# A change to a kernel

A Trainium2 kernel in raw Bass. Each change is traced through the code before it is run; then its result is given, and at the end why.

## The inputs

From the reference program:

~~~python
D_MODEL = 1024
BATCH = 1
SEQ = 1024
DEPTH = 1
SB_HEAD_DIM = 64
SB_WIDTH = D_MODEL // 4
SB_HEADS = SB_WIDTH // SB_HEAD_DIM
SB_BLOCK = 128
DN_HEAD_DIM = 128
DN_WIDTH = D_MODEL // 2
DN_HEADS = DN_WIDTH // DN_HEAD_DIM
DN_CONV = 4
DN_CHUNK = 64
HG_VAL_DIM = 64
HG_KEY_DIM = 64
HG_WIDTH = D_MODEL // 4
HG_HEADS = HG_WIDTH // HG_VAL_DIM
HG_KEY_WIDTH = HG_HEADS * HG_KEY_DIM
HG_CHUNK = 16
D_MIX = SB_WIDTH + DN_WIDTH + HG_WIDTH
SPLIT_SIZES = (SB_WIDTH, SB_WIDTH, SB_WIDTH,
               3 * DN_WIDTH, DN_WIDTH, DN_HEADS, DN_HEADS,
               HG_KEY_WIDTH, HG_KEY_WIDTH, HG_WIDTH, HG_WIDTH)
D_IN_PROJ = sum(SPLIT_SIZES)
D_FF = -(-8 * D_MODEL // (3 * 256)) * 256
EPS = 1e-6
kernel_name = "hybrid_sb_gdn_hgrn2_trunk"
_drawn_inputs = setup_inputs
def setup_inputs(seed: int = 0) -> dict:
    key = jax.random.key(seed)
    ks = jax.random.split(key, 20)
    f32 = jnp.float32
    def gain(k, shape):
        return 1.0 + 0.02 * jax.random.normal(k, shape, f32)
    dt = jnp.exp(jax.random.uniform(ks[6], (DEPTH, DN_HEADS), f32, math.log(1e-3), math.log(1e-1)))
    return {
        "x": jax.random.normal(ks[0], (BATCH, SEQ, D_MODEL), f32),
        "norm1": gain(ks[1], (DEPTH, D_MODEL)),
        "w_in": jax.random.normal(ks[2], (DEPTH, D_MODEL, D_IN_PROJ), f32) * D_MODEL ** -0.5,
        "sb_gain": gain(ks[3], (DEPTH, SB_HEAD_DIM)),
        "dn_conv": jax.random.normal(ks[4], (DEPTH, DN_CONV, 3 * DN_WIDTH), f32) * DN_CONV ** -0.5,
        "dn_a_log": jnp.log(jax.random.uniform(ks[5], (DEPTH, DN_HEADS), f32, 1.0, 16.0)),
        "dn_dt_bias": dt + jnp.log(-jnp.expm1(-dt)),
        "dn_gain": gain(ks[7], (DEPTH, DN_HEAD_DIM)),
        "hg_lb_logits": 0.1 * jax.random.normal(ks[8], (DEPTH, HG_KEY_WIDTH), f32),
        "hg_gain": gain(ks[9], (DEPTH, HG_VAL_DIM)),
        "w_out": jax.random.normal(ks[10], (DEPTH, D_MIX, D_MODEL), f32) * D_MIX ** -0.5,
        "norm2": gain(ks[11], (DEPTH, D_MODEL)),
        "w_gate": jax.random.normal(ks[12], (DEPTH, D_MODEL, D_FF), f32) * D_MODEL ** -0.5,
        "w_up": jax.random.normal(ks[13], (DEPTH, D_MODEL, D_FF), f32) * D_MODEL ** -0.5,
        "w_down": jax.random.normal(ks[14], (DEPTH, D_FF, D_MODEL), f32) * D_FF ** -0.5,
        "final_norm": gain(ks[15], (D_MODEL,)),
    }
def setup_inputs(seed=0):
    import zlib
    import numpy as np
    out = dict(_drawn_inputs(seed))
    spreads = {}
    factors = {'norm1': 3.024,
     'sb_gain': 5.097,
     'dn_gain': 7.365,
     'hg_gain': 8.0,
     'norm2': 4.456,
     'final_norm': 2.861}
    for name, (base, spread) in spreads.items():
        noise = np.random.default_rng([zlib.crc32(name.encode()), seed]).standard_normal(out[name].shape)
        drawn = base * np.exp(spread * noise) if base else spread * noise
        out[name] = __import__('jax').numpy.asarray(drawn.astype(out[name].dtype))
    for name, factor in factors.items():
        out[name] = (out[name] * factor).astype(out[name].dtype)
    return out
~~~

## The kernel

This version passes the check below. Parts that the changes do not touch are left out, as marked.

~~~python
import concourse.bass as bass
from concourse import mybir
from contextlib import ExitStack
F32 = mybir.dt.float32
F32R = mybir.dt.float32r
BF16 = mybir.dt.bfloat16
I32 = mybir.dt.int32
ALU = mybir.AluOpType
ACT = mybir.ActivationFunctionType
AX = mybir.AxisListType
ds = bass.ds
P = 128
HALF = 512
EPS = 1e-6
LEVELS = 7
def trunk_program(nc, a, out):
    T, D = a["x"].shape[1:]
    F = a["w_gate"].shape[2]
    NT, KT, NF = T // P, D // P, F // P
    SBH = 4
    SBD = a["sb_gain"].shape[1]
    DNH = a["dn_a_log"].shape[1]
    HGD = a["hg_gain"].shape[1]
    SBW, DNW, HGW = SBH * SBD, DNH * P, D // 4
    NC = 3 * DNW // P
    C_DN = 3 * SBW
    C_Z = C_DN + 3 * DNW
    C_AB = C_Z + DNW
    C_HQ = C_AB + 2 * DNH
    C_HF, C_HI, C_HG = C_HQ + HGW, C_HQ + 2 * HGW, C_HQ + 3 * HGW
    def tile_of(kind, j, first, per_pass, at):
        return kind, first + j * P, per_pass * P, at + j * P
    Z_AT, G_AT, I_AT = 2 * DNW, 3 * DNW, 3 * DNW + HGW
    Q_AT, K_AT, HQ_AT, HF_AT, HK_AT = 0, DNH, 2 * DNH, 2 * DNH + 2, 2 * DNH + 4
# ... lines 35 to 41 stand in the diff
    W_FF = W_OUT + 2 * KT
    SB_AT = 3 * DNW + 2 * HGW
    TM = SB_AT + SBW
    UNITS = []
    for hp in range(2):
        for q in range(NT):
            for at in range(0, (q + 1) * P, HALF):
                for hh in range(2):
                    UNITS.append((hp, q, hh, at, min((q + 1) * P - at, HALF)))
    assert len(UNITS) == NH
    KINDS = [SLOTS[k // 2 % NS][0] for k in range(NH)]
    CONV = [kind == "conv" for kind in KINDS]
    GATED = [kind in ("conv", "swish", "swish_chan") for kind in KINDS]
    BY_DVE = [kind in ("swish", "swish_chan") for kind in KINDS]
    CHANNEL = [(NC // 2) * (k // 2 // NS) + (SLOTS[k // 2 % NS][1] - C_DN) // P if CONV[k] else -1 for k in range(NH)]
    IS_Q = [0 <= ch < DNH for ch in CHANNEL]
    IS_K = [DNH <= ch < 2 * DNH for ch in CHANNEL]
    IS_F = [kind == "chan" for kind in KINDS]
    TURNED = [kind in ("conv", "swish", "plain", "gate") for kind in KINDS]
    TOKM = [t and not q for t, q in zip(TURNED, IS_Q)]
    WHOLE = [not t for t in TURNED]
    ENDS = [hh == 1 and at + n == (q + 1) * P for hp, q, hh, at, n in UNITS]
    def before(items, k):
        return sum(1 for u in items[:max(k, 0)] if u)
    ntok, nend = before(TOKM, NH), before(ENDS, NH)
    tm_dram = nc.dram_tensor("projected_tm", [T, TM], F32, kind="Internal").ap()
    cm_dram = nc.dram_tensor("projected_cm", [HK_AT + 2, P, T], F32, kind="Internal").ap()
    gc_dram = nc.dram_tensor("decay_rows", [NT * DNH, P], F32, kind="Internal").ap()
# ... lines 70 to 76 left out
    with ExitStack() as ctx:
        sems = {}
# ... lines 79 to 82 left out
        act_h = sb("act_h", [P, KT, T], F32R)
        act_l = sb("act_l", [P, KT, T], F32R)
        w_h = sb("w_h", [P, 2, KT, P], F32R)
        w_l = sb("w_l", [P, 2, KT, P], F32R)
        with nc.sbuf_tensor("ff_wide", [P, 4, T], F32) as ff_wide:
            pass
        ff_h = sb("ff_h", [P, 2, T], F32R)
        ff_l = sb("ff_l", [P, 2, T], F32R)
# ... lines 91 to 115 left out
        AREA = 25600
        with nc.sbuf_tensor("below", [P, 10 * D], F32), nc.sbuf_tensor("turns", [P, 3, 2, 4, HALF], F32R) as turns:
            pass
# ... lines 119 to 124 stand in the diff
                    n *= s
                v = area[:, at[0]:at[0] + n]
                at[0] += n
                assert at[0] <= AREA, (at[0] / 256)
                if len(shape) == 2:
                    v = v.rearrange("p (a b) -> p a b", b=shape[1])
# ... lines 131 to 143 stand in the diff
            v = carve(2 * 4, HALF).rearrange("p (z k) c -> p z k c", z=2)
            return turns[:, n, 0], turns[:, n, 1], v[:, 1], v
        T2, T3, T4 = (high_low(n) for n in range(3))
        w_diff = carve(4, P)
        raw_2 = carve(2 * KT, P).rearrange("p (f k) c -> p f k c", f=2)
        tmp_2 = carve(HALF)
        tmp_0, tmp_1 = gain_row[:, 0:HALF], gain_row[:, HALF:]
        xn_2 = ff_wide[:, 0:2, :]
        junk_2 = T4[3][:, :, :, T - P - HALF:].rearrange("p z k c -> p (z k) c")
        T1 = (act_h[:, 0:4, HALF:], act_l[:, 0:4, HALF:], ff_wide[:, 2:4, :].rearrange("p f (k c) -> p (f k) c", c=HALF))
        lo_cols, hi_cols = slice(0, HALF), slice(HALF, T)
        MOVING = {"p1": (act_h[:, 0:4, lo_cols], act_l[:, 0:4, lo_cols]), "p2": (act_h[:, 4:8, lo_cols], act_l[:, 4:8, lo_cols]),
                  "p3": (act_h[:, 4:8, hi_cols], act_l[:, 4:8, hi_cols]), "p4": T4[0:2], "p5": T1[0:2], "p6": T2[0:2], "p7": T3[0:2]}
        last_h, last_l = (v.rearrange("p k c -> p (k c)").rearrange("p (f c) -> p f c", c=T) for v in T2[0:2])
# ... lines 158 to 164 stand in the diff
        keep, take, att, wt = (carve(2, HALF) for _ in range(4))
        rem = carve(2, T + 1)
        cv = carve(2, HALF)
        cs = carve(2, HALF)
        cact = carve(2, HALF)
        tm_stage = carve(2, 4, P)
        ab_t = cv[:, :, :].rearrange("p a b -> p (a b)")
        cw_rows = carve(P)
# ... lines 173 to 195 stand in the diff
        gate = carve(DNW + HGW)
        mix = carve(D)
        junk_dn = carve(DNH, P)
        junk_hg = carve(4, 64)
        banks = [ctx.enter_context(nc.psum_tensor(f"banks{i}", [P, 2, HALF], F32)) for i in range(4)]
# ... lines 201 to 206 left out
        for name in ("z_done", "keep_ready", "take_ready", "left_ready", "a_ready", "a_turned", "wt_ready", "av_done", "o_evac",
                     "mix_evac0", "mix_evac1", "conv_step", "conv_done", "sg_ready", "act_ready",
                     "tm_turned", "tm_ready", "tm_stored0", "tm_stored1", "cm_stored", "act_stored0", "act_stored1", "hk_stored0", "hk_stored1",
# ... lines 210 to 213 left out
        for name in """rows_loaded gains_loaded o_stored0 o_stored1 gr_loaded pa_loaded pb_loaded kt_loaded0 kt_loaded1 qt_loaded hin_loaded0 hin_loaded1
                gc_stored zeroed decay_dve decay_act decay_sums pre_act pre_dve
                x_done t_turned t_whole d_done ks_done qs_done h_p vn_done mt_done o_done su_done kdt_done hs_done kk_done kq_done ho_done m_turned
                f_ln hg_sq hg_r t_copied kdt vn act_high eb kde h_el dn_sq dn_r egr span
                r xy tt hs_new f_log h_b h_sc e_sub e_cut act_low s_new h_qe m at0 dn_t fin_dn fin_hg fin_sb
                qd at vb gated h_dl t_init qb kdc h_ke kd
# ... lines 220 to 232 left out
        def split_high(e, w, b, used=True):
            e.wait_ge(sems[f"w_loaded{b}"], 8 * (w - b) + 16)
            if used:
# ... lines 236 to 240 left out
        def dense_part(e, w, b, th, dst, first, last):
            if first == 0:
                e.wait_ge(sems["wl_ready"], w + 1)
            cols = slice(th * HALF, (th + 1) * HALF)
# ... lines 245 to 385 left out
        def first_act(e):
            for m, (w, th) in enumerate(FIRST_ORDER):
# ... lines 388 to 392 left out
                if w == W_AB:
                    e.activation(ab_t[0:8, th * HALF:(th + 1) * HALF], first_bank(m)[0:8, :], ACT.Copy).then_inc(sems["dense_evac"], 1)
# ... lines 395 to 467 left out
        def before_mixer_act(e):
            e.wait_ge(sems["q_sq"], before(IS_Q, NH))
            e.wait_ge(sems["k_sq"], before(IS_K, NH))
# ... lines 471 to 477 left out
        def before_mixer_dve(e):
            e.wait_ge(sems["q_sq"], before(IS_Q, NH))
            e.wait_ge(sems["decay_act"], 7)
            e.wait_ge(sems["pre_act"], 5)
            e.tensor_scalar(eps_q[:, :, :], ssq_qk[:, 0], EPS, P * EPS, ALU.add, ALU.mult).then_inc(sems["pre_dve"], 1)
            e.tensor_tensor(d_all[:, :, :], d_all[:, :, :], beta[:, :, :], ALU.mult).then_inc(sems["pre_dve"], 1)
            e.tensor_tensor(vbs[:, :, :], rk[:, :, :], beta[:, :, :], ALU.mult).then_inc(sems["pre_dve"], 1)
            e.wait_ge(sems["pre_dve"], 2)
            e.scalar_tensor_tensor(out=neg_d[:, :, :], in0=d_all[:, :, :], scalar=-1.0, in1=eg[:, :, :],
                                   op0=ALU.mult, op1=ALU.mult).then_inc(sems["pre_dve"], 1)
            e.wait_ge(sems["pre_dve"], 4)
# ... lines 489 to 498 left out
        def mix_free(e, k, th):
            last = k - 2 + th if k == NH else k - 2
            if last < 0:
                e.wait_ge(sems["dense_evac"], 2 * W_P1 - 1 + th)
            elif BY_DVE[last]:
                e.wait_ge(sems["act_ready"], before(GATED, last + 1))
            else:
                own = sum(1 for n in range(last % 2, last + 1, 2) if not BY_DVE[n])
                e.wait_ge(sems[f"mix_evac{last % 2}"], own)
        def mix_taken(e, k):
            e.wait_ge(sems[f"mix_evac{k % 2}"], sum(1 for n in range(k % 2, k + 1, 2) if not BY_DVE[n]))
# ... lines 510 to 515 stand in the diff
                reach(e, "act_ready", before(GATED, k + 1))
                e.dma_start(cm_dram[at, :, (k % 2) * HALF:(k % 2 + 1) * HALF], cact[:, k % 2, :]).then_inc(sems[f"act_stored{k % 2}"], 16)
            def store_forget(k):
                mix_taken(e, k)
                e.dma_start(cm_dram[HK_AT + k // 2 // NS, :, (k % 2) * HALF:(k % 2 + 1) * HALF], cs[:, k % 2, :]).then_inc(sems[f"hk_stored{k % 2}"], 16)
            def store_chan(k):
                s = k // 2
                i, at = s // NS, SLOTS[s % NS][3]
                if GATED[k]:
                    reach(e, "act_ready", before(GATED, k + 1))
# ... lines 526 to 528 left out
                e.dma_start(cm_dram[at + i:at + i + 1, :, :].rearrange("a p t -> p (a t)"),
                            raw[:, s % 2, 3:3 + T]).then_inc(sems["cm_stored"], 16)
            def store_tok(k):
                i, (kind, col, per, at) = k // 2 // NS, SLOTS[k // 2 % NS]
                at = (CHANNEL[k] - DNH) * P if kind == "conv" else per * i + at
                reach(e, "tm_ready", before(TOKM, k + 1))
                e.dma_start(tm_dram[(k % 2) * HALF:(k % 2 + 1) * HALF, at:at + P]
                            .rearrange("(j p) c -> p j c", p=P), tm_stage[:, k % 2]).then_inc(sems[f"tm_stored{k % 2}"], 16)
# ... lines 537 to 539 left out
                reach(e, "o_evac", u + 1)
                e.dma_start(tm_dram[q * P:(q + 1) * P, SB_AT + hp * P:SB_AT + (hp + 1) * P],
                            o_stage[:, u % 2]).then_inc(sems[f"o_stored{u % 2}"], 16)
# ... lines 543 to 548 stand in the diff
                    store_forget(k - 2)
                if 2 <= k < NH + 2 and WHOLE[k - 2] and k % 2 == 1:
                    store_chan(k - 2)
                if 4 <= k < NH + 4 and TOKM[k - 4]:
# ... lines 553 to 557 left out
        def mix_pe(e):
            e.wait_ge(sems["small_ready"], 6)
            e.wait_ge(sems["decay_dve"], 8)
            def scores(k):
                reach(e, "take_ready", k)
# ... lines 563 to 571 left out
                mm.then_inc(sems["z_done"], 1)
            def turn_weights(k):
# ... lines 574 to 578 left out
                mm.then_inc(sems["a_turned"], 1)
            def weigh(k):
# ... lines 581 to 590 left out
                mm.then_inc(sems["av_done"], 1)
            def turn(k):
                reach(e, "tm_ready", before(TOKM, k))
                reach(e, "q_sq", before(IS_Q, k))
                if GATED[k]:
                    reach(e, "act_ready", before(GATED, k + 1))
                    src = cact[:, k % 2, :]
                else:
                    mix_taken(e, k)
                    src = raw[:, k // 2 % 2, 3 + (k % 2) * HALF:3 + (k % 2 + 1) * HALF]
# ... lines 601 to 615 left out
        def mix_act(e):
# ... lines 617 to 637 left out
            def sticks(k):
                n = UNITS[k][4]
                reach(e, "z_done", k // 2 + 1)
# ... lines 641 to 643 left out
                e.activation(take[:, k % 2, 0:n], Z[k % 2][:, 0:n], ACT.Sigmoid, scale=SBD ** -0.5).then_inc(sems["take_ready"], 1)
            def weights(k):
                n = UNITS[k][4]
                reach(e, "a_turned", k + 1)
                reach(e, "av_done", k - 1)
                e.activation(wt[:, k % 2, 0:n], AT[k % 2][:, 0:n], ACT.Copy).then_inc(sems["wt_ready"], 1)
            def conv_gate(k):
                reach(e, "conv_done", before(CONV, k + 1))
                reach(e, "act_ready", before(GATED, k - 1))
                forgotten(k)
                e.activation(cs[:, k % 2, :], cv[:, k % 2, :], ACT.Sigmoid).then_inc(sems["sg_ready"], 1)
            def query_squares(k):
                reach(e, "tm_turned", before(TURNED, k + 1))
                reach(e, "q_sq", before(IS_Q, k))
# ... lines 658 to 661 left out
            def key_squares(k):
                reach(e, "tm_ready", before(TOKM, k + 1))
                reach(e, "q_sq", before(IS_Q, k))
                reach(e, "k_sq", before(IS_K, k))
# ... lines 666 to 678 left out
            for k in range(NH + 5):
# ... lines 680 to 687 left out
                if 1 <= k <= NH and CONV[k - 1]:
                    conv_gate(k - 1)
                if 3 <= k < NH + 3 and IS_Q[k - 3]:
                    query_squares(k - 3)
                if 4 <= k < NH + 4 and IS_K[k - 4]:
# ... lines 693 to 698 stand in the diff
                e.wait_ge(sems[f"tm_stored{half}"], 16 * (ntok // 2))
                e.wait_ge(sems[f"o_stored{half}"], 16 * (nend // 2))
                e.wait_ge(sems[f"act_stored{half}"], 16 * ((before(IS_Q, NH) + before(IS_K, NH)) // 2))
                e.wait_ge(sems[f"hk_stored{half}"], 16 * (before(IS_F, NH) // 2))
            e.wait_ge(sems["gc_stored"], 16)
            e.wait_ge(sems["q_sq"], before(IS_Q, NH))
            e.wait_ge(sems["k_sq"], before(IS_K, NH))
            e.wait_ge(sems["o_sq"], nend)
            e.wait_ge(sems["av_done"], NH)
        def mix_pool(e):
            def left_after(k):
                hp, q, hh, at, n = UNITS[k]
                reach(e, "left_ready", k + 1)
                reach(e, "take_ready", k + 1)
                reach(e, "a_turned", k - 1)
# ... lines 714 to 718 left out
        def mix_dve(e):
# ... lines 720 to 728 left out
            def convolve(k):
                s = k // 2
                n = before(CONV, k)
                ch = CHANNEL[k]
                at = (k % 2) * HALF
                mix_taken(e, k)
                reach(e, "sg_ready", before(GATED, k - 1))
                reach(e, "act_ready", before(GATED, k - 1))
                e.tensor_scalar(cv[:, k % 2], raw[:, s % 2, at + 3:at + 3 + HALF], cw[:, 3, ch:ch + 1], None, ALU.mult).then_inc(sems["conv_step"], 1)
                for tap in range(2, -1, -1):
                    e.wait_ge(sems["conv_step"], 3 * n + 3 - tap)
                    ins = e.scalar_tensor_tensor(out=cv[:, k % 2], in0=raw[:, s % 2, at + tap:at + tap + HALF],
                                                 scalar=cw[:, tap, ch:ch + 1], in1=cv[:, k % 2], op0=ALU.mult, op1=ALU.add)
                    ins.then_inc(sems["conv_step" if tap else "conv_done"], 1)
            def gated(k):
                s, kind = k // 2, KINDS[k]
                reach(e, "sg_ready", before(GATED, k + 1))
                dst = cact[:, k % 2, :]
                if kind == "swish_chan":
                    reach(e, "cm_stored", 16 * (before(WHOLE, 2 * (s - 1)) // 2))
                    reach(e, "tm_turned", before(TURNED, 2 * (s - 1)))
                    dst = raw[:, s % 2, 3 + (k % 2) * HALF:3 + (k % 2 + 1) * HALF]
                else:
                    reach(e, "tm_turned", before(TURNED, k - 1))
                    reach(e, f"act_stored{k % 2}", 16 * sum(1 for n in range(k % 2, k, 2) if IS_Q[n] or IS_K[n]))
# ... lines 754 to 796 left out
        def live(c, upto=NT):
            return 0 <= c < upto
        def mixer_sync(e):
            def load_decays(c):
                reach(e, "e_cut", c)
                reach(e, "egr", c)
                e.dma_start(gr[:, :, :], gc_dram[c * DNH:(c + 1) * DNH, :].partition_broadcast(P)).then_inc(sems["gr_loaded"], 16)
            def load_rows(c):
                reach(e, "vb", c)
                reach(e, "kd", c)
                e.dma_start(pa[:, :], tm_dram[c * P:(c + 1) * P, 0:2 * DNW]).then_inc(sems["pa_loaded"], 16)
            def load_rest(c):
# ... lines 809 to 812 left out
                e.dma_start(pb[:, :], tm_dram[c * P:(c + 1) * P, 2 * DNW:]).then_inc(sems["pb_loaded"], 16)
            def load_keys(c):
                reach(e, "ks_done", c - 1)
                reach(e, "kq_done", c - 1)
                e.dma_start(kT[:, c % 2], cm_dram[K_AT:K_AT + DNH, :, c * P:(c + 1) * P].rearrange("a p c -> p a c")).then_inc(sems[f"kt_loaded{c % 2}"], 16)
            def load_queries(c):
                reach(e, "kq_done", c)
                reach(e, "qd", c)
                e.dma_start(qT[:, :, :], cm_dram[Q_AT:Q_AT + DNH, :, c * P:(c + 1) * P].rearrange("a p c -> p a c")).then_inc(sems["qt_loaded"], 16)
            def load_channels(c):
                reach(e, "h_p", 4 * (c - 1))
                reach(e, "qb", c - 1)
                reach(e, "kdc", c - 1)
                reach(e, "f_log", c - 1)
                reach(e, "h_qe", NX * (c - 1))
                reach(e, "h_ke", NX * (c - 1))
                e.dma_start(hin[:, c % 2], cm_dram[HQ_AT:HQ_AT + 6, :, c * P:(c + 1) * P].rearrange("a p c -> p a c")).then_inc(sems[f"hin_loaded{c % 2}"], 16)
# ... lines 830 to 842 stand in the diff
                    load_channels(v)
        def mixer_pe(e):
            LOW, HIGH = slice(0, 64), slice(64, P)
            def pack(c, lv):
                e.wait_ge(sems["tt"], NX * c + lv)
                e.wait_ge(sems["m"], c + 1)
                for h in range(DNH):
                    if lv == LAST:
                        mm = e.matmul(bank(0)[LOW, 256 + h * 64:256 + (h + 1) * 64], mm_[HIGH, h, LOW], tb1[HIGH, c % 2, h, :], start=True, stop=True)
                        continue
                    for rows in (LOW, HIGH):
                        mm = e.matmul(bank(0)[rows, h * 32:(h + 1) * 32], mm_[rows, h, rows], right(tb1[rows, c % 2], 2 ** lv)[:, h], start=True, stop=True)
                mm.then_inc(sems["x_done"], 1)
            def turn(c, lv):
                e.wait_ge(sems["tt"], NX * c + lv + 1)
                reach(e, "t_copied", NU * c + lv)
                for h in range(DNH):
                    for rows in (LOW, HIGH):
                        mm = e.matmul(bank(1)[rows, h * 64:(h + 1) * 64], tb1[rows, c % 2, h, :], ident[rows, rows], start=True, stop=True)
# ... lines 862 to 872 left out
            def key_state(c):
# ... lines 874 to 876 left out
                for h in range(DNH):
                    mm = e.matmul(bank(4)[:, h * P:(h + 1) * P], kT[:, c % 2, h, :], state[:, h, :], start=True, stop=True)
                mm.then_inc(sems["ks_done"], 1)
            def query_state(c):
                e.wait_ge(sems["qd"], c + 1)
                reach(e, "s_new", c)
                reach(e, "fin_dn", c)
                for h in range(DNH):
                    mm = e.matmul(bank(5)[:, h * P:(h + 1) * P], qd[:, h, :], state[:, h, :], start=(h == 0), stop=False, skip_group_check=True)
                mm.then_inc(sems["qs_done"], 1)
            def scores(c, q):
# ... lines 888 to 907 left out
                mm.then_inc(sems["h_p"], 1)
# ... lines 909 to 927 left out
            def query_intra(c):
                e.wait_ge(sems["vn"], c + 1)
                e.wait_ge(sems["at"], c + 1)
                for h in range(DNH):
                    mm = e.matmul(bank(5)[:, h * P:(h + 1) * P], at[:, c % 2, h, :], vnew[:, h, :], start=False, stop=True, skip_group_check=True)
                mm.then_inc(sems["o_done"], 1)
            def state_update(c):
                e.wait_ge(sems["kd"], c + 1)
# ... lines 936 to 940 left out
            def turn_keys(c):
                e.wait_ge(sems["kdc"], c + 1)
# ... lines 943 to 946 left out
            def gated_state(c):
                e.wait_ge(sems["kdt"], c + 1)
# ... lines 949 to 959 left out
            def key_query(c):
                e.wait_ge(sems["qt_loaded"], 16 * (c + 1))
# ... lines 962 to 965 left out
            def gated_out(c):
                e.wait_ge(sems["qb"], c + 1)
# ... lines 968 to 970 left out
                if c < NT - 1:
                    e.wait_ge(sems["kdt"], c + 1)
# ... lines 973 to 988 left out
            def step(t):
# ... lines 990 to 1050 left out
                if t == NT - 1:
                    out_product(e, 1)
                if live(t):
# ... lines 1054 to 1061 stand in the diff
                e.activation(dst, src, func, **kw).then_inc(sems[name], 1)
            def softplus(c):
                e.wait_ge(sems[f"hin_loaded{c % 2}"], 16 * (c // 2 + 1))
                reach(e, "h_b", 2 * c)
                act(hls[:, :, :], hin[:, c % 2, 2:4, :], ACT.Abs, "f_ln")
                e.wait_ge(sems["f_ln"], 3 * c + 1)
                act(hls[:, :, :], hls[:, :, :], ACT.Exp, "f_ln", scale=-1.0)
                e.wait_ge(sems["f_ln"], 3 * c + 2)
                act(hls[:, :, :], hls[:, :, :], ACT.Ln, "f_ln", bias=1.0)
# ... lines 1071 to 1086 left out
            def whole_inverse(c):
                e.wait_ge(sems["tt"], NX * c + NX - 1)
                reach(e, "vn_done", c)
                e.activation(t_full[0:64, :, 0:64], tb1[0:64, c % 2], ACT.Copy)
                act(t_full[64:P, :, 64:P], tb1[64:P, c % 2], ACT.Copy, "t_whole")
            def keys_turned(c):
                e.wait_ge(sems["kdt_done"], c + 1)
                reach(e, "hs_done", c)
                act(kdt[:, :, :], groups(bank(7)[:, 0:2 * P]), ACT.Copy, "kdt")
            def new_values(c):
                e.wait_ge(sems["vn_done"], c + 1)
                reach(e, "o_done", c)
                reach(e, "su_done", c)
                act(vnew[:, :, :], heads(bank(4)), ACT.Copy, "vn")
# ... lines 1101 to 1103 left out
            def from_start(c):
                e.wait_ge(sems["h_b"], 2 * c + 2)
                reach(e, "hs_new", c - 1)
                reach(e, "qb", c - 1)
                act(eb[:, c % 2], hb[:, :, :], ACT.Exp, "eb")
            def to_end(c):
                reach(e, "kdt_done", c - 1)
                for g in range(2):
                    act(kdc[:, c % 2, g, :], hb[:, g, :], ACT.Exp, "kde", scale=-1.0, bias=hb[:, g, P - 1:P])
# ... lines 1113 to 1115 left out
            def squares(c):
                e.wait_ge(sems["o_done"], c + 1)
# ... lines 1118 to 1128 left out
            def decays(c):
                e.wait_ge(sems["gr_loaded"], 16 * (c + 1))
                reach(e, "qd", c)
                act(egr[:, :, :], gr[:, :, :], ACT.Exp, "egr")
                e.wait_ge(sems["e_cut"], c + 1)
                act(span[:, :, :], span[:, :, :], ACT.Exp, "span", scale=-1.0)
            def step(t):
# ... lines 1136 to 1173 left out
                    lengths(t)
                if live(v):
                    decays(v)
# ... lines 1177 to 1184 stand in the diff
                e.tensor_tensor(dst, x, y, op).then_inc(sems[name], 1)
            def residual(c):
                e.wait_ge(sems["ks_done"], c + 1)
                e.wait_ge(sems["vb"], c + 1)
                for h in range(DNH):
                    ins = e.scalar_tensor_tensor(out=vb[:, h, :], in0=bank(4)[:, h * P:(h + 1) * P], scalar=neg_d[:, c, h:h + 1],
                                                 in1=vb[:, h, :], op0=ALU.mult, op1=ALU.add)
# ... lines 1192 to 1208 left out
            def update(c, lv):
# ... lines 1210 to 1217 left out
                if lv == LAST:
                    reach(e, "vn_done", c)
                    e.tensor_scalar(t_full[0:64, :, 64:P], bank(0)[0:64, 0:DNH * 64].rearrange("p (h c) -> p h c", c=64), -1.0, None,
                                    ALU.mult).then_inc(sems["tt"], 1)
                    return
                dst = right(tb1[:, c % 2], s)
                tt(dst, dst, blocks(new, s), ALU.subtract, "tt")
            def gated_state(c):
                e.wait_ge(sems["hs_done"], c + 1)
                e.wait_ge(sems["ho_done"], c + 1)
                for g in range(2):
                    for hh in range(2):
                        rows = slice(hh * 64, hh * 64 + 64)
                        ins = e.scalar_tensor_tensor(out=hstate[rows, g, rows], in0=hstate[rows, g, rows],
                                                     scalar=eb[rows, c % 2, g, P - 1:P],
                                                     in1=bank(6)[rows, g * P + hh * 64:g * P + hh * 64 + 64], op0=ALU.mult, op1=ALU.add)
                ins.then_inc(sems["hs_new"], 1)
            def log_sigmoids(c):
                e.wait_ge(sems["f_ln"], 3 * c + 3)
                e.scalar_tensor_tensor(out=hls[:, :, :], in0=hin[:, c % 2, 2:4, :], scalar=0.0, in1=hls[:, :, :],
                                       op0=ALU.min, op1=ALU.subtract).then_inc(sems["f_log"], 1)
            def running(c):
# ... lines 1240 to 1243 left out
                for g in range(2):
                    e.tensor_tensor_scan(hb[:, g, :], ones[:, :], hls[:, g, :], 0.0, ALU.mult, ALU.add).then_inc(sems["h_b"], 1)
            def take(c, lv):
                e.wait_ge(sems["h_p"], 4 * c + lv // 2 + 1)
# ... lines 1248 to 1260 left out
            def apart(c):
                e.wait_ge(sems["gr_loaded"], 16 * (c + 1))
# ... lines 1263 to 1266 left out
                absolute_value(e, span[:, :, :], span[:, :, :]).then_inc(sems["e_cut"], 1)
# ... lines 1268 to 1282 left out
            def with_decay(c):
                e.wait_ge(sems["kk_done"], c + 1)
                e.wait_ge(sems["span"], c + 1)
# ... lines 1286 to 1290 left out
            def scores(c):
                e.wait_ge(sems["kq_done"], c + 1)
                e.wait_ge(sems["span"], c + 1)
# ... lines 1294 to 1319 left out
            def step(t):
# ... lines 1321 to 1382 left out
                    scores(v)
                    pack(v, 0)
                    update(v, 0)
# ... lines 1386 to 1399 stand in the diff
                e.tensor_tensor(dst, x, y, op).then_inc(sems[name], 1)
            def decayed_queries(c):
                e.wait_ge(sems["qt_loaded"], 16 * (c + 1))
                e.wait_ge(sems["egr"], c + 1)
                reach(e, "qs_done", c)
                tt(qd[:, :, :], qT[:, :, :], egr[:, :, :], ALU.mult, "qd")
# ... lines 1406 to 1408 left out
            def values(c):
                e.wait_ge(sems["pa_loaded"], 16 * (c + 1))
                reach(e, "vn_done", c)
                tt(vb[:, :, :], heads(pa[:, DNW:]), per_head(vbs, c), ALU.mult, "vb")
            def gates(c):
# ... lines 1414 to 1416 left out
                for at_, n in ((0, DNW), (DNW, HGW)):
                    src = pb[:, (Z_AT if at_ == 0 else G_AT) - 2 * DNW:]
                    ins = e.tensor_tensor(gate[:, at_:at_ + n], src[:, 0:n], gain_row[:, SBW + at_:SBW + at_ + n], ALU.mult)
                ins.then_inc(sems["gated"], 1)
            def spread(c, lv):
# ... lines 1422 to 1425 left out
                mid = left(hb[:, :, :], h)[:, :, :, h - 1:h].to_broadcast([P, 2, 64 // h, h])
                tt(right(el[:, lv], h), right(hb[:, :, :], h), mid, ALU.subtract, "h_dl")
                tt(left(el[:, lv], h), mid, left(hb[:, :, :], h), ALU.subtract, "h_dl")
            def unit(c):
                reach(e, "t_whole", c - 1)
                reach(e, "x_done", NU * (c - 1))
                tt(tb1[:, c % 2], ident_2[:, :].unsqueeze(1).to_broadcast([P, DNH, 64]),
                   ones[:, 0:64].unsqueeze(1).to_broadcast([P, DNH, 64]), ALU.mult, "t_init")
            def from_start(c):
                e.wait_ge(sems["eb"], c + 1)
                reach(e, "ho_done", c - 1)
                tt(qb[:, c % 2], hin[:, c % 2, 0:2, :], eb[:, c % 2], ALU.mult, "qb")
            def to_end(c):
                e.wait_ge(sems["kde"], 2 * c + 2)
                tt(kdc[:, c % 2], kdc[:, c % 2], hin[:, c % 2, 4:6, :], ALU.mult, "kdc")
            def keys(c, lv):
                e.wait_ge(sems["h_el"], 2 * c + (1 if lv < 3 else 2))
                reach(e, "h_p", 4 * (c - 1) + lv // 2 + 1)
                h = half_of(lv)
                tt(left(hqk[:, lv], h), left(hin[:, c % 2, 4:6, :], h), left(el[:, lv], h), ALU.mult, "h_ke")
            def decayed_keys(c):
                e.wait_ge(sems["pa_loaded"], 16 * (c + 1))
                reach(e, "su_done", c)
                tt(kd[:, :, :], heads(pa[:, 0:DNW]), per_head(rest, c), ALU.mult, "kd")
            def step(t):
# ... lines 1451 to 1469 left out
                    for lv in range(LEVELS):
                        keys(u, lv)
                if live(u, NT - 1):
# ... lines 1473 to 1480 stand in the diff
            return bank(i % 2 if i < 4 else 4 + i % 2)
        def out_tile(i):
            return w_out[:, :, i % KT * P:(i % KT + 1) * P]
# ... lines 1484 to 1514 left out
        def out_taken(e, i):
# ... lines 1516 to 1518 left out
            split_high(e, W_OUT + i + 2, (W_OUT + i) % 2, used=False)
# ... lines 1520 to 1613 left out
        def ff_sync(e):
# ... lines 1615 to 1627 left out
            e.dma_start(final_row, a["final_norm"].partition_broadcast(P)).then_inc(sems["gain_loaded"], 16)
        def ff_pe(e):
# ... lines 1630 to 1657 left out
            def product(s, i):
# ... lines 1659 to 1662 left out
                if i == 0:
                    if kind == "gate" and p > 1:
                        e.wait_ge(sems["silu"], silu_made(p - 1, 1))
                    else:
                        e.wait_ge(sems["ffv"], 1 if kind == "gate" else ff_gained(p - 1, 1 if p > 1 else 2))
# ... lines 1668 to 1717 left out
        def ff_act(e):
# ... lines 1719 to 1727 left out
            def ff_high(p, q):
# ... lines 1729 to 1734 left out
                e.activation(ff_part(ff_h, last_h, p, f, slice(th * HALF, (th + 1) * HALF)), gs_at(q), ACT.Copy).then_inc(sems["ff_high"], 1)
# ... lines 1736 to 1972 left out
        def last_act(e):
            for c in range(2 * NT):
# ... lines 1975 to 1978 left out
                e.activation(last_junk, x_sb[:, t, n * HALF:(n + 1) * HALF], ACT.Square, accum_out=dst[:, t:t + 1]).then_inc(sems["norm_ssq"], 1)
# ... lines 1980 to 1993 left out
        def _(e):
# ... lines 1995 to 1999 left out
            e.dma_start(dt_row[:, :], a["dn_dt_bias"][0].partition_broadcast(P)).then_inc(sems["rows_loaded"], 16)
            e.dma_start(rate_log[:, :], a["dn_a_log"][0].partition_broadcast(P)).then_inc(sems["rows_loaded"], 16)
            first_sync(e)
            e.wait_ge(sems["decay_dve"], 8)
            e.dma_start(gc_dram, gc_rows[:, :]).then_inc(sems["gc_stored"], 16)
            e.wait_ge(sems["norm_xn"], NT)
            for first, n, width, name in ((0, SBH, SBD, "sb_gain"), (SBW, DNH, P, "dn_gain"), (SBW + DNW, 4, HGD, "hg_gain")):
                for h in range(n):
# ... lines 2008 to 2014 stand in the diff
            e.wait_ge(sems["qs_done"], NT)
            e.wait_ge(sems["kd"], NT - 1)
# ... lines 2017 to 2022 stand in the diff
            e.wait_ge(sems["gated"], NT)
            e.dma_start(gain_row[:, :], a["norm2"][0].partition_broadcast(P)).then_inc(sems["gain_loaded"], 16)
            out_sync(e)
# ... lines 2026 to 2032 left out
        def _(e):
            assert masks(e) == CONSTS
# ... lines 2035 to 2040 left out
        def _(e):
            e.dma_start(gain_row[:, :], a["norm1"][0].partition_broadcast(P)).then_inc(sems["gain_loaded"], 16)
# ... lines 2043 to 2056 left out
        def _(e):
# ... lines 2058 to 2066 left out
        def _(e):
# ... lines 2068 to 2088 left out
~~~

## The check

Each version is built for the chip and then run in the instruction-level simulator with its race detector on. The run must end, and the outputs must be finite and agree with the reference within bounds. A version can fail by a data race, a semaphore race, a deadlock, NaN or inf, wrong values, a read of memory that it has not written, or a refusal by the build. The simulator fills memory that was never written with NaN and refuses most reads of bytes that still belong to an earlier tile.

## Change 1, to the kernel above

~~~diff
--- before.py
+++ after.py
@@ -35,7 +35,7 @@
     dn = [tile_of("conv", j, C_DN, NC // 2, 0) for j in range(NC // 2)]
     zz = [tile_of("swish", j, C_Z, 2, Z_AT) for j in range(2)]
     SLOTS = [dn[0], zz[0], dn[1], tile_of("plain", 0, C_HI, 1, I_AT), dn[2], tile_of("swish_chan", 0, C_HQ, 1, HQ_AT),
-             dn[3], zz[1], dn[4], tile_of("gate", 0, C_HG, 1, G_AT), dn[5], tile_of("chan", 0, C_HF, 1, HF_AT)]
+             dn[3], tile_of("chan", 0, C_HF, 1, HF_AT), dn[4], tile_of("gate", 0, C_HG, 1, G_AT), dn[5], zz[1]]
     NS = len(SLOTS)
     NH = 4 * NS
     W_AB, W_P1, W_OUT = 0, 7, 7 + 2 * NS
@@ -119,6 +119,8 @@
         area = sb("area", [P, AREA])
         def carver():
             at = [0]
+            def used():
+                return at[0]
             def carve(*shape):
                 n = 1
                 for s in shape:
@@ -131,13 +133,13 @@
                 if len(shape) == 3:
                     v = v.rearrange("p (a b c) -> p a b c", b=shape[1], c=shape[2])
                 return v
-            return carve
-        carve = carver()
+            return carve, used
+        carve, used = carver()
         x_sb = carve(NT, D)
         x_t = carve(4, HALF)
         xn = carve(2, D)
         junk = carve(D)
-        carve = carver()
+        carve, used = carver()
         carve(NT, D)
         gs = carve(4, HALF)
         def high_low(n):
@@ -158,7 +160,7 @@
         final_row = gs[:, 0:2, :].rearrange("p a b -> p (a b)")
         out_sb = area[:, 8192 + 2048 + 4096:8192 + 2048 + 4096 + NT * D].rearrange("p (t d) -> p t d", d=D)
         last_junk = raw_2[:, 0, 0:4, :].rearrange("p k c -> p (k c)")
-        carve = carver()
+        carve, used = carver()
         sb_t = carve(6, T)
         v_tm = carve(NT, SBW)
         raw = carve(2, T + 3)
@@ -173,23 +175,23 @@
         cw = carve(4, NC)
         o_stage = carve(2, P)
         junk_q, junk_o = carve(4, P), carve(2, SBD)
-        carve = carver()
-        span, egr, gr, mm_, qT, t_full = (carve(DNH, P) for _ in range(6))
+        carve, used = carver()
+        span, egr, gr, mm_, qT = (carve(DNH, P) for _ in range(5))
+        kT = carve(2 * DNH, P).rearrange("p (z h) c -> p z h c", z=2)
         xy, xy_last, tb0 = carve(DNH, 32), carve(DNH, 64), carve(DNH, 64)
+        tb1 = carve(2 * DNH, 64).rearrange("p (z h) c -> p z h c", z=2)
+        at = carve(2 * DNH, P).rearrange("p (z h) c -> p z h c", z=2)
+        assert used() <= 6 * T
+        hin = carve(12, P).rearrange("p (z n) c -> p z n c", z=2)
+        pa = carve(2 * DNW)
+        hls, hb = (carve(2, P) for _ in range(2))
         el = carve(LEVELS * 2, P).rearrange("p (n g) c -> p n g c", g=2)
-        qd, vb = carve(DNH, P), carve(DNH, P)
-        kT = carve(2 * DNH, P).rearrange("p (z h) c -> p z h c", z=2)
-        pa = carve(2 * DNW)
-        tb1 = carve(2 * DNH, 64).rearrange("p (z h) c -> p z h c", z=2)
-        kd, state = carve(DNH, P), carve(DNH, P)
-        hls, hb, kdt = (carve(2, P) for _ in range(3))
-        kdc = carve(4, P).rearrange("p (z g) c -> p z g c", z=2)
-        at = carve(2 * DNH, P).rearrange("p (z h) c -> p z h c", z=2)
-        vnew = carve(DNH, P)
-        hin = carve(12, P).rearrange("p (z n) c -> p z n c", z=2)
         hqk = carve(LEVELS * 2, P).rearrange("p (n g) c -> p n g c", g=2)
+        eb, qb, kdc = (carve(4, P).rearrange("p (z g) c -> p z g c", z=2) for _ in range(3))
+        vb, qd, kd, t_full = (carve(DNH, P) for _ in range(4))
+        assert used() <= 6 * T + NT * SBW + 2 * (T + 3) + 8 * HALF + 2 * (T + 1)
+        state, vnew, kdt = carve(DNH, P), carve(DNH, P), carve(2, P)
         sc = carve(4, P).rearrange("p (z g) c -> p z g c", g=2)
-        eb, qb = (carve(4, P).rearrange("p (z g) c -> p z g c", z=2) for _ in range(2))
         hstate = carve(2, P)
         pb = carve(TM - 2 * DNW)
         hv = pb[:, I_AT - 2 * DNW:I_AT - 2 * DNW + HGW]
@@ -510,6 +512,13 @@
         def unit_of(k):
             hp, q, hh, at, n = UNITS[k]
             return hp * NT + q
+        def load_early(e):
+            e.wait_ge(sems["gc_stored"], 16)
+            e.wait_ge(sems["act_stored0"], 16 * ((before(IS_Q, NH) + before(IS_K, NH)) // 2))
+            e.wait_ge(sems["z_done"], NH // 2)
+            e.dma_start(gr[:, :, :], gc_dram[0:DNH, :].partition_broadcast(P)).then_inc(sems["gr_loaded"], 16)
+            e.dma_start(kT[:, 0], cm_dram[K_AT:K_AT + DNH, :, 0:P].rearrange("a p c -> p a c")).then_inc(sems["kt_loaded0"], 16)
+            e.dma_start(qT[:, :, :], cm_dram[Q_AT:Q_AT + DNH, :, 0:P].rearrange("a p c -> p a c")).then_inc(sems["qt_loaded"], 16)
         def lead_sync(e):
             def store_act(k):
                 at = (Q_AT if IS_Q[k] else K_AT - DNH) + CHANNEL[k]
@@ -543,6 +552,8 @@
             for w in range(W_P1, W_P1 + 3):
                 lead_tile(e, w)
             for k in range(NH + 5):
+                if k == NH:
+                    load_early(e)
                 if 2 <= k < NH + 2 and (IS_Q[k - 2] or IS_K[k - 2]):
                     store_act(k - 2)
                 if 2 <= k < NH + 2 and IS_F[k - 2]:
@@ -693,6 +704,17 @@
                     key_squares(k - 4)
                 if 4 <= k < NH + 4 and ENDS[k - 4]:
                     out_squares(k - 4)
+        def mostly_mixed(e):
+            e.wait_ge(sems["cm_stored"], 16 * 4)
+            for half in range(2):
+                e.wait_ge(sems[f"tm_stored{half}"], 16 * (before(TOKM, NH - 2) // 2))
+                e.wait_ge(sems[f"act_stored{half}"], 16 * ((before(IS_Q, NH) + before(IS_K, NH)) // 2))
+                e.wait_ge(sems[f"hk_stored{half}"], 16 * (before(IS_F, NH) // 2))
+            e.wait_ge(sems["gc_stored"], 16)
+            e.wait_ge(sems["z_done"], NH // 2)
+            e.wait_ge(sems["conv_done"], before(CONV, NH))
+            e.wait_ge(sems["a_turned"], NH)
+            e.wait_ge(sems["av_done"], NH)
         def mixed_to_dram(e):
             e.wait_ge(sems["cm_stored"], 16 * 4)
             for half in range(2):
@@ -830,13 +852,15 @@
             load_channels(0)
             for t in TIMES:
                 u, v = t + 1, t + 2
-                if live(v):
+                if live(v) and v > 0:
                     load_decays(v)
                 if live(u):
                     load_rows(u)
+                if t == 0:
+                    mixed_to_dram(e)
                 if live(t):
                     load_rest(t)
-                if live(v):
+                if live(v) and v > 0:
                     load_keys(v)
                     load_queries(v)
                 if live(v) and v > 0:
@@ -1054,8 +1078,14 @@
                     gated_out(t)
                 if live(v):
                     m_turn(v)
-            e.wait_ge(sems["zeroed"], 4)
+            e.wait_ge(sems["take_ready"], NH)
+            mix_free(e, NH, 1)
             for t in TIMES:
+                if t == -1:
+                    mix_free(e, NH, 0)
+                    e.wait_ge(sems["zeroed"], 1)
+                if t == 0:
+                    e.wait_ge(sems["zeroed"], 4)
                 step(t)
         def mixer_act(e):
             def act(dst, src, func, name, **kw):
@@ -1177,8 +1207,11 @@
                 if live(u):
                     inverse(u, 5)
                     whole_inverse(u)
-            e.wait_ge(sems["zeroed"], 4)
             for t in TIMES:
+                if t == -1:
+                    e.wait_ge(sems["zeroed"], 1)
+                if t == 0:
+                    e.wait_ge(sems["zeroed"], 4)
                 step(t)
         def mixer_dve(e):
             def tt(dst, x, y, op, name):
@@ -1386,14 +1419,14 @@
                 if live(t):
                     final_sb(t)
                     final_dn(t)
-            e.wait_ge(sems["zeroed"], 4)
             e.wait_ge(sems["gains_loaded"], 16 * (SBH + DNH + 4))
             for t in TIMES:
+                if t == -1:
+                    e.wait_ge(sems["zeroed"], 1)
+                if t == 0:
+                    e.wait_ge(sems["zeroed"], 4)
                 step(t)
         def mixer_pool(e):
-            mixed_to_dram(e)
-            for v in (sc[:, :, :, :], state[:, :, :], hstate[:, :, :], t_full[:, :, :]):
-                e.memset(v, 0.0).then_inc(sems["zeroed"], 1)
             e.wait_ge(sems["gains_loaded"], 16 * (SBH + DNH + 4))
             e.wait_ge(sems["decay_act"], 7)
             def tt(dst, x, y, op, name):
@@ -1473,8 +1506,17 @@
                     decayed_keys(u)
                 if t == NT - 1:
                     split_low(e, W_OUT + 1, (W_OUT + 1) % 2)
-            e.wait_ge(sems["pre_dve"], 4)
             for t in TIMES:
+                if t == -2:
+                    e.wait_ge(sems["z_done"], NH // 2)
+                if t == -1:
+                    mostly_mixed(e)
+                    e.memset(t_full[:, :, :], 0.0).then_inc(sems["zeroed"], 1)
+                    e.wait_ge(sems["pre_dve"], 4)
+                if t == 0:
+                    mixed_to_dram(e)
+                    for v in (sc[:, :, :, :], state[:, :, :], hstate[:, :, :]):
+                        e.memset(v, 0.0).then_inc(sems["zeroed"], 1)
                 step(t)
         NO = 2 * KT
         def out_bank(i):
@@ -2008,7 +2050,7 @@
                     at = first + h * width
                     e.dma_start(gain_row[:, at:at + width], a[name][0].partition_broadcast(P)).then_inc(sems["gains_loaded"], 16)
             lead_sync(e)
-            mixed_to_dram(e)
+            mostly_mixed(e)
             mixer_sync(e)
             load_tile(e, W_OUT + 2, W_OUT % 2, out_tile(2))
             e.wait_ge(sems["vn_done"], NT)
@@ -2017,6 +2059,9 @@
             e.wait_ge(sems["h_qe"], NX * NT)
             e.wait_ge(sems["h_ke"], NX * NT)
             for n in range(NT // 2):
+                if n == 2:
+                    e.wait_ge(sems["o_done"], NT)
+                    e.wait_ge(sems["h_p"], 4 * NT)
                 e.dma_start(x_sb[:, 2 * n:2 * n + 2, :], x_rows[:, 2 * n:2 * n + 2, :]).then_inc(sems[f"x_loaded{n}"], 16)
             load_tile(e, W_OUT + 3, (W_OUT + 3) % 2, out_tile(3))
             e.wait_ge(sems["fin_sb"], NT)
~~~

### Trace

1. Hunks in order.
- `SLOTS`: `chan` moves from slot 11 to 7, `zz[1]` from 7 to 11.
- `carver` also returns `used`; all callers unpack two names.
- Mixer layout in `area` is permuted, with two asserts.
- `load_early`: early loads of `gr`, `kT[:,0]`, `qT`, called at k == NH in the lead sync loop.
- `mostly_mixed`: a weaker `mixed_to_dram`.
- `mixer_sync`: chunk 0 of decays, keys and queries is skipped; `mixed_to_dram` moves to t == 0.
- `mixer_pe`, `mixer_act`, `mixer_dve`: `zeroed` is awaited as 1 at t = -1 and 4 at t = 0; PE adds `take_ready` and `mix_free`.
- `mixer_pool`: memsets are split; `z_done`, `mostly_mixed` and `pre_dve` waits are staged.
- Final sync: `mostly_mixed` replaces `mixed_to_dram`; x loads n >= 2 wait for `o_done` and `h_p`.

2. Python names. `used` closes over the local `at = [0]` of `carver`, so the later `at = carve(...)` does not touch it. `split_high(..., used=True)` has its own parameter. Names resolve.

3. Layout in fp32 columns. Five of 512 give 2560; `kT` to 3584; `xy` 3712; `xy_last` 3968; `tb0` 4224; `tb1` 4736; `at` 5760. First assert: 5760 <= 6144. Then `hin` 7296, `pa` 8320, `hls`/`hb` 8832, `el` 10624, `hqk` 12416, `eb`/`qb`/`kdc` 13952, `vb` 14464, `qd` 14976, `kd` 15488, `t_full` 16000. Second assert bound: 6144+2048+2054+4096+2050 = 16392. It holds. After it come `state` 16512, `vnew` 17024, `kdt` 17280, `sc` 17792, `hstate` 18048, `pb` 19328. The tail from `pb` keeps its place, since the total before it is a permutation.

4. Lead layout: `sb_t` 0-6144, `v_tm` to 8192, `raw` to 10246, `keep/take/att/wt` to 14342, `rem` to 16392, `cv` to 17416, `cs` to 18440, `cact` to 19464.

5. Slot move. Is a token or a store lost? Slot 23 is now `swish`, k = 46, 47, both TOKM. `store_tok` runs for `4 <= k < NH + 4` inside `range(NH + 5)`, so both are stored. WHOLE slots are 5, 7, 17, 19, which is four `cm_stored` stores, matching `16 * 4`. Slots 5 and 7 share `raw[:,1]`, so a close reuse arises. The count pattern `before(WHOLE, 2 * (s - 1)) // 2` gives 1 at s = 7 and 2 at s = 9, which is the needed number; the wait on the `chan` and `gate` writers is left out. After `chan` comes a conv, whose `conv_gate` calls `forgotten(k)` as for the old neighbour.

6. `load_early`. `gr` 1024-1536, `qT` 2048-2560 and `kT[:,0]` 2560-3072 all lie in `sb_t`. `z_done` rises once per pair; NH = 48, so 24 means every score has read it. DRAM: columns 0:128 come only from even k. The last key channel is 7, slot 14, k = 28. `act_stored0` needs 16 * 8 = 128, all even stores. `gc_stored` covers the decays. Waiting for `act_stored0` alone is enough.

7. Does the sync queue block itself at k = 48? Issued so far: act, forget and chan stores up to 45, token stores up to 43. Scores for pair 23 need `take_ready` >= 46. Token evacuations feeding turns before k = 46 need `tm_stage` slots from two items earlier, at most 43. Slots 22 and 23 need no cm or hk store. No cycle appears in the printed lines; the PE loop body is left out.

8. Semaphore counts after the skip. `gr_loaded` and `qt_loaded` get 16 for chunk 0 from `load_early`, `kt_loaded0` too; `load_decays(v)` starts at v = 1. The waits `16 * (c + 1)` still match.

9. `mostly_mixed` on `tm_stored`. It waits for all but the last store per half. Can the last store's increments meet it? `store_tok(46)` waits for its `tm_ready`, whose evacuation reuses `tm_stage[:,0]`, so the previous store must have landed. That reuse wait is in left-out lines. Given it, only ordered increments reach the value.

10. Which data is missing then? Slot 23: `at` = 128 and `per` = 256, i = 1, so the tile lands at Z_AT+384, in columns beyond 2*DNW. `pa` reads `0:2 * DNW`, untouched by it. SB columns are also only in `pb`. `load_rest(0)` follows `mixed_to_dram` at t == 0. Channel rows for `hin` wait for full `cm_stored` and `hk_stored`. No stale DRAM read.

11. SBUF freed by `mostly_mixed`. `hin` and `pa` overlap `v_tm` (`av_done` NH) and `raw` up to 8320. `raw[:,0]` is last read by slot 22's convolve (`conv_done` full). `raw[:,1]` is last read by the turn of slot 21, whose stores are in `before(TOKM, NH - 2)`. `swish` does not use `raw` in the printed gated path. `el`, `hqk`, `eb`, `qb`, `kdc` overlap `raw` through `wt`; the chain take, left, att, wt ends in `av_done`.

12. `t_full` and possibly `qd` are written by Pool over `rem`. The printed waits of `left_after` take `left_ready` up to 48, so the scan's writes are finished, and the later use is on Pool's own queue. The Trainium skill's GPSIMD page warns that consecutive Pool instructions do not synchronise the cores; here Pool's own reads of `rem` are covered by the `av_done` NH wait of `mostly_mixed`, which stands before the `t_full` memset and ends the chain take, left, att, wt.

13. Regions beyond 16392. `state`, `sc`, `hstate` are zeroed only at t = 0 after `mixed_to_dram`. `kdt` (17024-17280) lies over `cv[:,1]`. Could it be written at t = -1 too early? It needs `kdc`, which needs `kde`, which reads `hb` after DVE's scan, which follows all of `mix_dve`; ACT's own sigmoid reads precede it. Closed. Whether `sc` is touched at t = -1 is in left-out step bodies.

14. `zeroed`: Pool increments for `t_full` first, then three more. A wait for 1 means `t_full`, for 4 all. `whole_inverse(u)` needs `t_full` at t = -1 and has it.

15. PSUM. At t = -2 PE waits `take_ready` NH, freeing Z, and `mix_free(e, NH, 1)`, which is `last` = 47, by DVE, so `act_ready` full. At t = -1 it waits for the other half. `pack` and `turn` also need `tt` and `m` from mixer DVE. The banks of `key_query` and the turn/O banks are left out, so a collision there cannot be tested.

16. Deadlock in the mixer. Sync t = -1 waits `e_cut` 1, `egr` 1, `kq_done` 1, `qd` 1, none of which needs `zeroed` 4. Pool at t = 0 waits only for lead work that sync issued earlier. `pre_dve` at t = -1 precedes `values`, the first printed user of `vbs`, on `pa`. No cycle.

17. x reload, 0-8192. n = 1 covers `qT`, `kT`; the last key-query product precedes `vn_done` on PE, where the Trainium skill's TensorE page says matmuls complete in program order. n = 2 covers `at` (`o_done` NT) and part of `hin`. n = 3 covers `hin` and `pa`: `h_qe`, `h_ke`, `h_p`, `kd`, and `vb` through `vn_done`. The `qb` read of `hin[:,1]` for chunk 7 has no own wait. In Pool's step the printed tail after `keys(u, lv)` holds only `decayed_keys(u)`, so a `from_start(u)` comes before the last `h_ke`; its index is left out.

18. Weighing. The riskiest new access is the x reload over `hin`, closed by `e.wait_ge(sems["h_ke"], NX * NT)` and the `h_p` wait if `qb` runs one chunk ahead. Second is the early PE work in unseen banks, guarded by `mix_free` and `take_ready`. Every printed count and overlap closes, so a pass is expected, with a race as the remaining risk.

Verdict before the run: it passes the check (chance of passing: 73 in 100).

### Result

The version passed the check. It also gave the right result on a Trainium2 chip.

## Why change 1 passed

A near version failed with a data race:

~~~text
RaceCondition: Single-core race (core 0)
WRITE(area) without proper synchronization with prior op READ(area) which is PE instruction #3867, but this WRITE is only synchronized with PE instructions through #3850. The current op is SDMA packets on HWDGE queue of SP (qSPDynamicHW) engines 0,1,2,3,4,5,6,7,8,9,10,11,12,13,14,15 (#176 on engine 0).
Prior Instruction I-13290 :  PE Matmult wait:S[at]>=8 out=[dt.float32@banks2_set+512:[[1024, 128], [1, 128]]] in=[dt.float32@area_set+16512:[[25600, 128], [1, 128]], dt.float32@area_set+5248:[[25600, 128], [1, 128]]] start_tensor_calc=False stop_tensor_calc=True tile_size=(128, 128) tile_position=(0, 0) 
[cut]
~~~

From that version to this one:

~~~diff
--- before.py
+++ after.py
@@ -2060,4 +2060,7 @@
             e.wait_ge(sems["h_ke"], NX * NT)
             for n in range(NT // 2):
+                if n == 2:
+                    e.wait_ge(sems["o_done"], NT)
+                    e.wait_ge(sems["h_p"], 4 * NT)
                 e.dma_start(x_sb[:, 2 * n:2 * n + 2, :], x_rows[:, 2 * n:2 * n + 2, :]).then_inc(sems[f"x_loaded{n}"], 16)
             load_tile(e, W_OUT + 3, (W_OUT + 3) % 2, out_tile(3))
~~~

The move of `at` is where this could most easily have broken. In the new layout `at` takes `area` columns 4736 to 5760, with `at[:, 1]` at 5248. The x reload writes 2048 columns per trip over 0 to 8192, so trip n = 2 writes 4096 to 6144. In the old layout `at` began at 11392, beyond the reload.

The near version's message names the pair: an SP DMA write against a PE matmul reading `area_set+5248` and `area_set+16512`, waiting `S[at]>=8`. Column 16512 is `vnew`, so this is `query_intra(7)`, head 0, into bank 5. The `vn_done` wait does not cover it, because `query_intra` waits for `vn`, which ACT raises only after `vn_done`. The message says PE was synchronized only through #3850, while the read is #3867.

`e.wait_ge(sems["o_done"], NT)` closes it: `o_done` rises on the last matmul of `query_intra`, and the Trainium skill's TensorE page says matmuls complete in program order. The wait stands before trip n = 2 on the issuing engine, so n = 3 follows it too. The deciding rule, that a write must be ordered after the earlier read, comes from the message. What the added `h_p` wait alone prevents is not run.

The trace in hindsight. The forecast was right. Step 17 decided it: "n = 2 covers `at` (`o_done` NT)".

False steps:
- Step 10, "`at` = 128": the slot entry is Z_AT+128 = 1152; its result Z_AT+384 = 1408 is right.
- Step 13, "Regions beyond 16392": `state` takes columns 16000 to 16512, so most of it lies under `rem`, which ends at 16392. Its memset still stands after `mixed_to_dram` at t = 0.
- Step 16, "waits only for lead work that sync issued earlier": `mixed_to_dram` also waits for `q_sq`, `k_sq`, `o_sq` and `av_done`, raised by compute engines.
- Step 17, "holds only `decayed_keys(u)`": the printed tail also holds `split_low`.
- Step 18, "Every printed count and overlap closes": step 17 had left the `qb` read of `hin` open.

Steps 5, 7, 9, 13, 15 and 17 lean on left-out lines. The pass settles the doubts about `raw` reuse, the last `tm_stored`, the PE banks and the `qb` read for the simulator; the chip run gave the right result.

To carry over. When a layout change moves a buffer under a region that a later DMA refills, recompute each refill trip's columns and find, for every buffer beneath, a wait whose count includes its last reader, not just an earlier stage of the same chunk.
